# Residual seeded into the out-projection accumulators by identity matmuls, with the second RMS norm reading PSUM directly

A Trainium2 kernel in raw Bass, reviewed for correctness before it was run.

## The reference

~~~python
import math
import jax, jax.numpy as jnp
from jax import lax
import numpy as np
D_MODEL = 1024
BATCH = 1
SEQ = 256
DEPTH = 1
NSA_HEADS = 8
NSA_KV_HEADS = 2
NSA_HEAD_DIM = 64
CMP_BLOCK = 32
CMP_STRIDE = 16
CMP_HIDDEN = 256
SEL_BLOCK = 64
SEL_TOPK = 8
WINDOW = 512
Q_BLOCK = 64
FORCE_BONUS = 1e4
GLA_HEADS = 4
GLA_KEY_DIM = 64
GLA_VAL_DIM = 128
GLA_CHUNK = 64
GLA_GATE_RANK = 16
GLA_TAU = 16.0
ROPE_THETA = 500000.0
ROPE_DIM = NSA_HEAD_DIM // 4
N_EXPERTS = 32
TOP_K = 4
D_FF = 1024
SWIGLU_LIMIT = 7.0
SWIGLU_ALPHA = 1.702
EXPERT_BLOCK = 256
EPS = 1e-6
NEG_INF = -1e30
NSA_WIDTH = NSA_HEADS * NSA_HEAD_DIM
NSA_KV_WIDTH = NSA_KV_HEADS * NSA_HEAD_DIM
GLA_KEY_WIDTH = GLA_HEADS * GLA_KEY_DIM
GLA_WIDTH = GLA_HEADS * GLA_VAL_DIM
IN_SIZES = (NSA_WIDTH, NSA_KV_WIDTH, NSA_KV_WIDTH, NSA_KV_WIDTH, NSA_KV_WIDTH, NSA_KV_WIDTH, NSA_KV_WIDTH,
            NSA_HEADS * 3, GLA_KEY_WIDTH, GLA_KEY_WIDTH, GLA_WIDTH, GLA_GATE_RANK, GLA_WIDTH)
IN_WIDTH = sum(IN_SIZES)
kernel_name = 'hybrid_nsa_gla_moe_block'
def rms_norm(t, g):
    tf = t.astype(jnp.float32)
    y = tf * lax.rsqrt(jnp.mean(tf * tf, axis=-1, keepdims=True) + EPS) * g.astype(jnp.float32)
    return y.astype(t.dtype)
def masked_softmax(s, mask):
    s = jnp.where(mask, s.astype(jnp.float32), NEG_INF)
    m = jnp.max(s, axis=-1, keepdims=True)
    p = jnp.exp(s - m) * mask
    den = jnp.sum(p, axis=-1, keepdims=True)
    return p / jnp.where(den > 0, den, 1.0)
def apply_partial_rope(t, positions):
    half = ROPE_DIM // 2
    inv_freq = jnp.exp(-math.log(ROPE_THETA) * jnp.arange(0, ROPE_DIM, 2, dtype=jnp.float32) / ROPE_DIM)
    ang = positions.astype(jnp.float32)[..., None] * inv_freq
    cos = jnp.cos(ang)[:, :, None, :]
    sin = jnp.sin(ang)[:, :, None, :]
    tf = t.astype(jnp.float32)
    x1 = tf[..., :half]
    x2 = tf[..., half:ROPE_DIM]
    out = jnp.concatenate([x1 * cos - x2 * sin, x2 * cos + x1 * sin, tf[..., ROPE_DIM:]], axis=-1)
    return out.astype(t.dtype)
def compress_blocks(t, pos_emb, w1, w2):
    B, S, Hk, dh = t.shape
    n_cmp = (S - CMP_BLOCK) // CMP_STRIDE + 1
    blk_idx = jnp.arange(n_cmp)[:, None] * CMP_STRIDE + jnp.arange(CMP_BLOCK)[None, :]
    tb = t[:, blk_idx] + pos_emb[None, None, :, None, :]
    tb = tb.transpose(0, 1, 3, 2, 4).reshape(B, n_cmp, Hk, CMP_BLOCK * dh)
    return jax.nn.silu(tb @ w1) @ w2
def nsa_mixer(q, k_c, v_c, k_s, v_s, k_w, v_w, gate_logits, positions, q_norm_g, k_norm_g,
              cmp_pos_k, cmp_w1_k, cmp_w2_k, cmp_pos_v, cmp_w1_v, cmp_w2_v):
    B, S = q.shape[0], q.shape[1]
    Hk = NSA_KV_HEADS
    G = NSA_HEADS // Hk
    dh = NSA_HEAD_DIM
    scale = dh ** -0.5
    kv = lambda t: t.reshape(B, S, Hk, dh)
    q = rms_norm(q.reshape(B, S, NSA_HEADS, dh), q_norm_g)
    q_rot = apply_partial_rope(q, positions)
    qg = q.reshape(B, S, Hk, G, dh)
    t_idx = jnp.arange(S)
    kc = rms_norm(compress_blocks(kv(k_c), cmp_pos_k, cmp_w1_k, cmp_w2_k), k_norm_g[0])
    vc = compress_blocks(kv(v_c), cmp_pos_v, cmp_w1_v, cmp_w2_v)
    n_cmp = kc.shape[1]
    cmp_start = jnp.arange(n_cmp) * CMP_STRIDE
    mask_c = (cmp_start + CMP_BLOCK - 1)[None, :] <= t_idx[:, None]
    s_c = jnp.einsum('bskgd,bnkd->bkgsn', qg, kc) * scale
    p_c = masked_softmax(s_c, mask_c)
    o_cmp = jnp.einsum('bkgsn,bnkd->bskgd', p_c.astype(vc.dtype), vc)
    n_sel = S // SEL_BLOCK
    k_sel = min(SEL_TOPK, n_sel)
    j = jnp.arange(n_sel)
    overlap = ((cmp_start[None, :] < (j[:, None] + 1) * SEL_BLOCK) &
               (cmp_start[None, :] + CMP_BLOCK > j[:, None] * SEL_BLOCK)).astype(jnp.float32)
    imp = jnp.einsum('bkgsn,jn->bksj', p_c, overlap)
    cur = t_idx // SEL_BLOCK
    valid = j[None, :] <= cur[:, None]
    forced = (j[None, :] == 0) | (j[None, :] == cur[:, None]) | (j[None, :] == cur[:, None] - 1)
    score = jnp.where(valid, imp + jnp.where(forced, FORCE_BONUS, 0.0), NEG_INF)
    _, sel_idx = lax.top_k(score, k_sel)
    ks = apply_partial_rope(rms_norm(kv(k_s), k_norm_g[1]), positions)
    ks_blocks = ks.reshape(B, n_sel, SEL_BLOCK, Hk, dh).transpose(0, 3, 1, 2, 4)
    vs_blocks = kv(v_s).reshape(B, n_sel, SEL_BLOCK, Hk, dh).transpose(0, 3, 1, 2, 4)
    kw = apply_partial_rope(rms_norm(kv(k_w), k_norm_g[2]), positions).transpose(0, 2, 1, 3)
    vw = kv(v_w).transpose(0, 2, 1, 3)
    pad = ((0, 0), (0, 0), (WINDOW, 0), (0, 0))
    kw_pad = jnp.pad(kw, pad)
    vw_pad = jnp.pad(vw, pad)
    n_qb = S // Q_BLOCK
    q_blocks = q_rot.reshape(B, n_qb, Q_BLOCK, Hk, G, dh).swapaxes(0, 1)
    idx_blocks = sel_idx.reshape(B, Hk, n_qb, Q_BLOCK, k_sel).transpose(2, 0, 1, 3, 4)
    b_ix = jnp.arange(B)[:, None, None, None]
    h_ix = jnp.arange(Hk)[None, :, None, None]
    def block_attn(args):
        c, qb, ib = args
        tq = c * Q_BLOCK + jnp.arange(Q_BLOCK)
        kg = ks_blocks[b_ix, h_ix, ib]
        vg = vs_blocks[b_ix, h_ix, ib]
        s = jnp.einsum('bqkgd,bkqnld->bkgqnl', qb, kg) * scale
        kpos = ib[..., None] * SEL_BLOCK + jnp.arange(SEL_BLOCK)
        m = (kpos <= tq[None, None, :, None, None])[:, :, None]
        shp = s.shape
        p = masked_softmax(s.reshape(shp[:4] + (k_sel * SEL_BLOCK,)),
                           m.reshape(B, Hk, 1, Q_BLOCK, k_sel * SEL_BLOCK)).reshape(shp)
        o_sel = jnp.einsum('bkgqnl,bkqnld->bqkgd', p.astype(vg.dtype), vg)
        kwin = lax.dynamic_slice_in_dim(kw_pad, c * Q_BLOCK, Q_BLOCK + WINDOW, axis=2)
        vwin = lax.dynamic_slice_in_dim(vw_pad, c * Q_BLOCK, Q_BLOCK + WINDOW, axis=2)
        jpos = c * Q_BLOCK - WINDOW + jnp.arange(Q_BLOCK + WINDOW)
        mw = (jpos[None, :] <= tq[:, None]) & (jpos[None, :] > tq[:, None] - WINDOW) & (jpos[None, :] >= 0)
        s_w = jnp.einsum('bqkgd,bkjd->bkgqj', qb, kwin) * scale
        p_w = masked_softmax(s_w, mw)
        o_win = jnp.einsum('bkgqj,bkjd->bqkgd', p_w.astype(vwin.dtype), vwin)
        return o_sel, o_win
    o_sel, o_win = lax.map(block_attn, (jnp.arange(n_qb), q_blocks, idx_blocks))
    o_sel = o_sel.swapaxes(0, 1).reshape(B, S, Hk, G, dh)
    o_win = o_win.swapaxes(0, 1).reshape(B, S, Hk, G, dh)
    gates = jax.nn.sigmoid(gate_logits.astype(jnp.float32)).reshape(B, S, Hk, G, 3).astype(o_cmp.dtype)
    o = gates[..., 0:1] * o_cmp + gates[..., 1:2] * o_sel + gates[..., 2:3] * o_win
    return o.reshape(B, S, NSA_WIDTH)
def gla_mixer(q, k, v, gate_lr, r, w_gate, b_gate, norm_g):
    B, S = q.shape[0], q.shape[1]
    H, dk, dv, C = GLA_HEADS, GLA_KEY_DIM, GLA_VAL_DIM, GLA_CHUNK
    n_ch = S // C
    f32 = jnp.float32
    log_a = jax.nn.log_sigmoid((gate_lr @ w_gate + b_gate).astype(f32)) / GLA_TAU
    def to_chunks(t, d):
        return t.astype(f32).reshape(B, n_ch, C, H, d).transpose(0, 3, 1, 2, 4)
    qf = to_chunks(q, dk) * (dk ** -0.5)
    kf = to_chunks(k, dk)
    vf = to_chunks(v, dv)
    b = jnp.cumsum(to_chunks(log_a, dk), axis=3)
    b_last = b[:, :, :, -1:, :]
    q_dec = qf * jnp.exp(b)
    k_dec = kf * jnp.exp(-b)
    k_state = kf * jnp.exp(b_last - b)
    causal = jnp.tril(jnp.ones((C, C), dtype=bool))
    attn = jnp.where(causal, jnp.einsum('bhncd,bhnsd->bhncs', q_dec, k_dec), 0.0)
    o_intra = jnp.einsum('bhncs,bhnse->bhnce', attn, vf)
    u = jnp.einsum('bhnsd,bhnse->bhnde', k_state, vf)
    decay = jnp.exp(b_last[:, :, :, 0, :])
    def step(state, inp):
        d, u_n = inp
        return d[..., None] * state + u_n, state
    _, s_prev = lax.scan(step, jnp.zeros((B, H, dk, dv), f32),
                         (decay.transpose(2, 0, 1, 3), u.transpose(2, 0, 1, 3, 4)))
    s_prev = s_prev.transpose(1, 2, 0, 3, 4)
    o_inter = jnp.einsum('bhncd,bhnde->bhnce', q_dec, s_prev)
    o = (o_intra + o_inter).transpose(0, 2, 3, 1, 4).reshape(B, S, H, dv)
    o = rms_norm(o, norm_g).reshape(B, S, GLA_WIDTH)
    return (o * jax.nn.silu(r.astype(f32))).astype(q.dtype)
def clamped_swiglu(h):
    x_glu = jnp.minimum(h[..., :D_FF], SWIGLU_LIMIT)
    x_lin = jnp.clip(h[..., D_FF:], -SWIGLU_LIMIT, SWIGLU_LIMIT)
    return x_glu * jax.nn.sigmoid(SWIGLU_ALPHA * x_glu) * (x_lin + 1.0)
def moe_ffn(h, w_router, b_router, w_gate_up, b_gate_up, w_down, b_down):
    B, S, D = h.shape
    xf = h.reshape(-1, D)
    M = xf.shape[0]
    logits = (xf @ w_router + b_router).astype(jnp.float32)
    top_vals, top_idx = lax.top_k(logits, TOP_K)
    gate = jax.nn.softmax(top_vals, axis=-1)
    A = M * TOP_K
    flat_e = top_idx.reshape(-1)
    flat_tok = jnp.arange(A, dtype=jnp.int32) // TOP_K
    order = jnp.argsort(flat_e)
    sorted_e = flat_e[order]
    sorted_tok = flat_tok[order]
    counts = jnp.zeros((N_EXPERTS,), jnp.int32).at[flat_e].add(1)
    padded = (counts + EXPERT_BLOCK - 1) // EXPERT_BLOCK * EXPERT_BLOCK
    start = jnp.cumsum(counts) - counts
    pend = jnp.cumsum(padded)
    pstart = pend - padded
    dest = pstart[sorted_e] + (jnp.arange(A, dtype=jnp.int32) - start[sorted_e])
    n_blocks = -(-(A + N_EXPERTS * (EXPERT_BLOCK - 1)) // EXPERT_BLOCK)
    R = n_blocks * EXPERT_BLOCK
    xs = jnp.zeros((R, D), xf.dtype).at[dest].set(xf[sorted_tok])
    block_e = jnp.minimum(jnp.searchsorted(pend, jnp.arange(n_blocks) * EXPERT_BLOCK, side='right'),
                          N_EXPERTS - 1)
    def expert_block(args):
        xb, e = args
        hgu = xb @ w_gate_up[e] + b_gate_up[e]
        return clamped_swiglu(hgu) @ w_down[e] + b_down[e]
    ys = lax.map(expert_block, (xs.reshape(n_blocks, EXPERT_BLOCK, D), block_e)).reshape(R, D)
    y_sorted = ys[dest] * gate.reshape(-1)[order][:, None].astype(ys.dtype)
    out = jax.ops.segment_sum(y_sorted, sorted_tok, num_segments=M)
    return out.reshape(B, S, D)
def setup_inputs(seed: int = 0) -> dict:
    key = jax.random.key(seed)
    ks = jax.random.split(key, 24)
    f32 = jnp.float32
    L = DEPTH
    dh = NSA_HEAD_DIM
    def nrm(k, shape, scale):
        return jax.random.normal(k, shape, f32) * scale
    x = nrm(ks[0], (BATCH, SEQ, D_MODEL), 1.0)
    offsets = jax.random.randint(ks[1], (BATCH, 1), 0, 1024, dtype=jnp.int32)
    positions = offsets + jnp.arange(SEQ, dtype=jnp.int32)[None, :]
    return {
        'x': x,
        'positions': positions,
        'norm1_g': 1.0 + nrm(ks[2], (L, D_MODEL), 0.02),
        'w_in': nrm(ks[3], (L, D_MODEL, IN_WIDTH), D_MODEL ** -0.5),
        'nsa_q_norm_g': 1.0 + nrm(ks[4], (L, dh), 0.02),
        'nsa_k_norm_g': 1.0 + nrm(ks[5], (L, 3, dh), 0.02),
        'cmp_pos_k': nrm(ks[6], (L, CMP_BLOCK, dh), 0.02),
        'cmp_w1_k': nrm(ks[7], (L, CMP_BLOCK * dh, CMP_HIDDEN), (CMP_BLOCK * dh) ** -0.5),
        'cmp_w2_k': nrm(ks[8], (L, CMP_HIDDEN, dh), CMP_HIDDEN ** -0.5),
        'cmp_pos_v': nrm(ks[9], (L, CMP_BLOCK, dh), 0.02),
        'cmp_w1_v': nrm(ks[10], (L, CMP_BLOCK * dh, CMP_HIDDEN), (CMP_BLOCK * dh) ** -0.5),
        'cmp_w2_v': nrm(ks[11], (L, CMP_HIDDEN, dh), CMP_HIDDEN ** -0.5),
        'gla_w_gate': nrm(ks[12], (L, GLA_GATE_RANK, GLA_KEY_WIDTH), GLA_GATE_RANK ** -0.5),
        'gla_b_gate': nrm(ks[13], (L, GLA_KEY_WIDTH), 0.1),
        'gla_norm_g': 1.0 + nrm(ks[14], (L, GLA_VAL_DIM), 0.02),
        'w_out': nrm(ks[15], (L, NSA_WIDTH + GLA_WIDTH, D_MODEL), (NSA_WIDTH + GLA_WIDTH) ** -0.5),
        'norm2_g': 1.0 + nrm(ks[16], (L, D_MODEL), 0.02),
        'w_router': nrm(ks[17], (L, D_MODEL, N_EXPERTS), D_MODEL ** -0.5),
        'b_router': nrm(ks[18], (L, N_EXPERTS), 0.01),
        'w_gate_up': nrm(ks[19], (L, N_EXPERTS, D_MODEL, 2 * D_FF), D_MODEL ** -0.5),
        'b_gate_up': nrm(ks[20], (L, N_EXPERTS, 2 * D_FF), 0.01),
        'w_down': nrm(ks[21], (L, N_EXPERTS, D_FF, D_MODEL), D_FF ** -0.5),
        'b_down': nrm(ks[22], (L, N_EXPERTS, D_MODEL), 0.01),
    }
def reference(x, positions, norm1_g, w_in, nsa_q_norm_g, nsa_k_norm_g, cmp_pos_k, cmp_w1_k, cmp_w2_k,
              cmp_pos_v, cmp_w1_v, cmp_w2_v, gla_w_gate, gla_b_gate, gla_norm_g, w_out, norm2_g,
              w_router, b_router, w_gate_up, b_gate_up, w_down, b_down):
    split_points = [int(p) for p in np.cumsum(IN_SIZES)[:-1]]
    for l in range(DEPTH):
        h = rms_norm(x, norm1_g[l])
        proj = h @ w_in[l]
        (nq, nkc, nvc, nks, nvs, nkw, nvw, ngate, gq, gk, gv, glr, gr) = jnp.split(proj, split_points, axis=-1)
        nsa_out = nsa_mixer(nq, nkc, nvc, nks, nvs, nkw, nvw, ngate, positions, nsa_q_norm_g[l], nsa_k_norm_g[l],
                            cmp_pos_k[l], cmp_w1_k[l], cmp_w2_k[l], cmp_pos_v[l], cmp_w1_v[l], cmp_w2_v[l])
        gla_out = gla_mixer(gq, gk, gv, glr, gr, gla_w_gate[l], gla_b_gate[l], gla_norm_g[l])
        x = x + jnp.concatenate([nsa_out, gla_out], axis=-1) @ w_out[l]
        h2 = rms_norm(x, norm2_g[l])
        x = x + moe_ffn(h2, w_router[l], b_router[l], w_gate_up[l], b_gate_up[l], w_down[l], b_down[l])
    return x
_drawn_inputs = setup_inputs
def setup_inputs(seed=0):
    import zlib
    import numpy as np
    out = dict(_drawn_inputs(seed))
    spreads = {}
    factors = {'nsa_q_norm_g': 4.544,
     'nsa_k_norm_g': 4.645,
     'cmp_pos_k': 8.0,
     'gla_norm_g': 2.667,
     'b_gate_up': 8.0,
     'b_down': 8.0,
     'cmp_pos_v': 3.745}
    for name, (base, spread) in spreads.items():
        noise = np.random.default_rng([zlib.crc32(name.encode()), seed]).standard_normal(out[name].shape)
        drawn = base * np.exp(spread * noise) if base else spread * noise
        out[name] = __import__('jax').numpy.asarray(drawn.astype(out[name].dtype))
    for name, factor in factors.items():
        out[name] = (out[name] * factor).astype(out[name].dtype)
    return out
~~~

## The kernel before

This version passed the check below.

Parts that the change does not touch are left out, as marked.

~~~python
import math
import numpy as np
import concourse.bass as bass
from concourse import mybir
from contextlib import ExitStack
F32 = mybir.dt.float32
F32R = mybir.dt.float32r
I32 = mybir.dt.int32
ALU = mybir.AluOpType
ACT = mybir.ActivationFunctionType
AX = mybir.AxisListType
P = 128
S, D = 256, 1024
NT = S // P
DK = D // P
DH = 64
HKV, G = 2, 4
HQ = HKV * G
NCMP, CST, CBL = 15, 16, 32
HID = 256
HKO = 32
NCW = HKO + NCMP
GH, DV, CH = 4, 128, 64
GTAU = 16.0
E, TOPK, FF = 32, 4, 1024
CAP = 64
ROUNDS = S // CAP
EPS = 1e-6
NEG = -1e30
SCALE = DH ** -0.5
THETA, RD = 500000.0, 16
LIMIT, ALPHA = 7.0, 1.702
IN_PIECES = [(0, 512), (512, 1024), (1024, 1304), (1304, 1816), (1816, 2328), (2328, 2856)]
NF = len(IN_PIECES) + 4
NSLOT = 6
SLOTW = [max([512] + [b - a for a, b in IN_PIECES[i::NSLOT]]) * DK for i in range(NSLOT)]
PIECES = 6
UP_COLS = [0, FF, 512, FF + 512]
UNITS = [(0, 1), (2, 3), (4, 5), (6,)]
NU = len(UNITS)
NV = NU - 1
SPLIT = sum(len(u) for u in UNITS)
RING = 2
PROJ = [("q", 0, 512), ("kv", 512, 512), ("w", 1024, 280), ("gqk", 1304, 512), ("gv", 1816, 512),
        ("glr", 2328, 16), ("gr", 2344, 512)]
GROUPS = [(br, ti, h) for br in range(2) for ti in range(NT) for h in range(HKV)]
PROJ_BANKS = [4, 5, 6, 7, 4, 5, 6, 7, 5, 6, 7, 5, 6, 7]
PT_BANKS = (2, 3)
O_BANKS = [(5, 6), (7, 5)]
N_SMALL = 14
N_CONST = 20
FILLER = -3e38
MAGIC = 12582912.0
TWO_PI = (6.28125, 0.0019340515136718750, 2 * math.pi - 6.28125 - 0.0019340515136718750)
PI32 = 3.1415925
def decoder_layer(nc, x, positions, norm1_g, w_in, nsa_q_norm_g, nsa_k_norm_g, cmp_pos_k, cmp_w1_k, cmp_w2_k,
# ... lines 57 to 59 left out
    with ctx:
        place = [(nc.sbuf_base + 31) // 32 * 32]
        def at(name, shape, dt, offset):
            return nc.alloc_sbuf_tensor_at(name, shape, dt, offset=offset)
        def sb(name, shape, dt=F32):
            words = int(np.prod(shape[1:]))
            t = at(name, shape, dt, place[0])
            place[0] += (words * 4 + 31) // 32 * 32
            return t
        stage = [sb(f"stage{i}", [P, SLOTW[i]]) for i in range(NSLOT)]
        ident = sb("ident", [P, P])
        ones = sb("ones", [P, P])
        stack_i = sb("stack_i", [P, CAP])
# ... lines 73 to 98 left out
        place[0] = shared
        xr = sb("xr", [P, NT, D])
        xn_at = place[0]
        xn = sb("xn", [P, NT, D])
        xt_at = place[0]
        xt = sb("xt", [P, DK, S])
        rr = sb("rr", [P, NT, 12, DH])
        kv = sb("kv", [P, NT, 512])
        gt = sb("gt", [P, NT, 24])
        glr = sb("glr", [P, NT, 16])
        gqk = sb("gqk", [P, NT, 512])
        gv_at = place[0]
        gv = sb("gv", [P, NT, 512])
        gr = sb("gr", [P, NT, 512])
        sq_at = place[0]
        sq = sb("sq", [P, NT, 12, DH])
        qt_at = place[0]
# ... lines 116 to 150 left out
        poss = sb("poss", [P, NT], I32)
        invf = sb("invf", [P, RD // 2])
        rope = sb("rope", [P, 5, NT, RD // 2])
        posl = sb("posl", [16, 2, P])
        post = sb("post", [P, 2, 16])
        kct = sb("kct", [P, NCMP])
        dect = sb("dect", [P, 2, 4])
        st = sb("st", [P, 800])
        assert place[0] <= nc.sbuf_usable_end, (place[0], nc.sbuf_usable_end)
        assert loop_end <= loga_at
        g1b = at("g1b", [P, D], F32, sq_at)
        junk = at("junk", [P, D], F32, qt_at)
        kx = at("kx", [P, 2, HKV, P], F32, xt_at)
        tb = at("tb", [P, 2, 16, NCW], F32, xt_at + 2048)
        g2b = at("g2b", [P, D], F32, xt_at)
        x1 = at("x1", [P, 2, 512], F32, sq_at)
        bdn = at("bdn", [E, D], F32, a_at)
        pb = at("pb", [P, 2, G * S], F32, xn_at)
        ot = at("ot", [P, DK, S], F32, xn_at)
        sta = at("sta", [P, 2, 3, DV], F32, sq_at)
        sgr = at("sgr", [P, NT, 512], F32, en_at)
        gsq = at("gsq", [P, NT, 512], F32, loga_at)
        brow = at("brow", [E, 2 * FF], F32, pt_at)
        h2t = at("h2t", [P, DK, S], F32, qt_at)
        gtt = at("gtt", [E, S], F32, pt_at)
        h2 = at("h2", [P, NT, D], F32, gv_at)
        h2s = at("h2s", [P, NT, 2, D], F32R, loga_at)
        yout = at("yout", [P, NT, D], F32, loga_at)
        pcs = at("pcs", [P, NT, G, DH], F32, sq_at + 4096)
        rtmp = at("rtmp", [P, 4, 12, RD // 2], F32, hid_at)
        otmp = at("otmp", [P, G * DH], F32, sq_at + 3072)
        otmp2 = at("otmp2", [P, NT, G * DH], F32, en_at)
        osum = rr[:, :, 0:HQ, :]
        go = gqk
        qd, kd, kstate = gqk[:, :, 0:256], en, es
        banks = [ctx.enter_context(nc.psum_tensor(f"bank{i}", [P, 512], F32)) for i in range(8)]
        t_bank, x_bank = banks[6], banks[7]
# ... lines 188 to 195 left out
                v = v.rearrange("p (a b c) -> p a b c", b=shape[1], c=shape[2])
            return v
        ms_x, rs_x, nw_x = stc(NT), stc(NT), stc(NT)
        ms_r, rs_r, nw_r = stc(NT, 12), stc(NT, 12), stc(NT, 12)
        ms_k, rs_k, nw_k = stc(1), stc(1), stc(1)
        ms_g, rs_g, nw_g = stc(NT, GH), stc(NT, GH), stc(NT, GH)
        ms_y, rs_y, nw_y = stc(NT), stc(NT), stc(NT)
        ms2 = stc(NT, 2)
        gsig = stc(NT, 24)
        cmax, cden = stc(NT, HQ), stc(NT, HQ)
        smax, sden, scoef = stc(8, G), stc(8, G), stc(8, G)
        lg, lgm = stc(NT, E + TOPK), stc(NT, E + TOPK)
        top, msk, gate, lgr = stc(NT, 8), stc(NT, E), stc(NT, E), stc(NT, E)
        gsum, ntop, cnts = stc(NT), stc(NT), stc(E)
        s = {n: ctx.enter_context(nc.semaphore("s_" + n)) for n in (
            "oc_read dec_full x1 x_added sqy rs_fine rsx_fine bdn "
            "proj_full h_full wo_full x g1 rounds block_full wl wl_pool yout out const hid g2 pv_full brow small act rope "
            "sin xt_full xt proj kx_full kx post_full post qt_full qt glrt_full glrt z_full absz e1 qr_full qrt "
            "sigh b_full bexp dec esd es ht_full hidt qdt_full qdt kct_full kct u_full sgr csub cexp pct_full pct "
            "pt_full pts nmax pexp ot_full ot h2 h2hi h2t_full h2t bias_full bias ntop gexp gt_full gtt unit_free "
            "wh xfill x_free merged gu comb hb yh yl sigm actf ahi dve ms_x xn ms_r rn tb qr_ready loga qd "
            "kc_full kcn ms_k at_full ats sta o_full go ms_g glaout cs_full csc pc oc_full osum_c sc_full soft "
            "pv_read osum ms_y h2s rt_full msk gate pos_full t_free loopdve a_hl onehot pgr pgw gslot rs_x rs_r "
            "rs_k rs_g rs_y stage0 stage1 stage2 stage3 stage4 stage5 ").split()}
        def split_k(w):
            return w.rearrange("(k p) n -> p k n", p=P)
        def slot(i, width):
            return stage[i % NSLOT][:, 0:DK * width].rearrange("p (k n) -> p k n", k=DK)
        def front_slot(i):
            if i < len(IN_PIECES):
                return slot(i, IN_PIECES[i][1] - IN_PIECES[i][0])
# ... lines 227 to 243 left out
        def front_used(eng, i):
# ... lines 245 to 248 left out
            else:
                eng.wait_ge(s["wo_full"], NT * (i - len(IN_PIECES) - 1))
        block = ctx.enter_context(nc.Block())
        @block.sync
        def _(sp):
            for ti in range(NT):
                sp.dma_start(xr[:, ti, :], x[0, ti * P:(ti + 1) * P, :]).then_inc(s["x"], 16)
            sp.dma_start(g1b[:], norm1_g[0].partition_broadcast(P)).then_inc(s["g1"], 16)
            for i in range(NF):
# ... lines 258 to 285 left out
        def _(pool):
# ... lines 287 to 291 left out
            def select(t, compare_op, fill, base, pattern, mult):
                step(nc.gpsimd.affine_select(out=t, in_=t, compare_op=compare_op, fill=fill, base=base,
                                             pattern=pattern, channel_multiplier=mult))
            step(nc.gpsimd.memset(ident[:], 0.0))
            select(ident[:], ALU.not_equal, 1.0, 0, [[-1, P]], 1)
            small = [
                (poss[:], positions[0].rearrange("(t p) -> p t", p=P)),
# ... lines 299 to 312 left out
            for dst, src in small:
                pool.dma_start(dst, src, allow_slow_non_contiguous=True).then_inc(s["small"], 16)
            assert len(small) == N_SMALL
            step(nc.gpsimd.memset(glrt[:], 1.0))
# ... lines 317 to 334 left out
            pool.wait_ge(s["hid"], 2)
            pool.dma_start(g2b[:], norm2_g[0].partition_broadcast(P)).then_inc(s["g2"], 16)
            pool.wait_ge(s["oc_full"], 2)
            pool.dma_start(brow[:], b_gate_up[0]).then_inc(s["brow"], 16)
            pool.wait_ge(s["bias_full"], 1)
            pool.dma_start(bdn[:], b_down[0]).then_inc(s["bdn"], 16)
            def split_low(it, j):
                ks = UNITS[-1]
# ... lines 343 to 352 left out
        def _(act):
# ... lines 354 to 374 left out
            def evac_one(n, name, width, ti):
# ... lines 376 to 382 left out
                elif name == "kv":
                    scaled(kv[:, ti, 0:256], b[:, 0:256])
                    scaled(rr[:, ti, HQ:HQ + 2, :], b[:, 256:384].rearrange("p (h d) -> p h d", h=2))
                    last = scaled(kv[:, ti, 256:384], b[:, 384:512])
                elif name == "w":
                    scaled(rr[:, ti, HQ + 2:HQ + 4, :], b[:, 0:128].rearrange("p (h d) -> p h d", h=2))
                    scaled(kv[:, ti, 384:512], b[:, 128:256])
                    last = scaled(gt[:, ti, :], b[:, 256:280])
                else:
                    dst = {"gqk": gqk, "gv": gv, "glr": glr, "gr": gr}[name]
                    last = scaled(dst[:, ti, :], b[:, 0:width])
                last.then_inc(s["proj"], 1)
# ... lines 395 to 410 left out
            rstd("x", ms_x, rs_x)
            act.wait_ge(s["rsx_fine"], 1)
            proj_evac(0, 4)
            act.wait_ge(s["rope"], 1)
# ... lines 415 to 469 left out
            nc.scalar.activation(es[:], es[:], ACT.Exp).then_inc(s["es"], 1)
            act.wait_ge(s["dec_full"], 1)
            nc.scalar.activation(dect[:], banks[7][:, 0:8].rearrange("p (h c) -> p h c", h=2), ACT.Exp)\
                .then_inc(s["dec"], 1)
# ... lines 474 to 493 left out
                nc.scalar.copy(ot[:, 4 + 2 * q:6 + 2 * q, :], banks[4 + q][:].rearrange("p (k t) -> p k t", k=2))\
                    .then_inc(s["ot"], 1)
            act.wait_ge(s["csub"], 1)
            for h in range(HKV):
                v = pcs[:, :, :, h * HKO:h * HKO + NCMP]
                nc.scalar.activation(v, v, ACT.Exp, scale=SCALE).then_inc(s["cexp"], 1)
            for ti in range(NT):
                act.wait_ge(s["pct_full"], ti + 1)
                nc.scalar.copy(pt[0:DH, 0, ti * 512:(ti + 1) * 512], banks[6 + ti][0:DH, :]).then_inc(s["pct"], 1)
            for q in range(2):
                act.wait_ge(s["ot_full"], q + 3)
                nc.scalar.copy(ot[:, 2 * q:2 * q + 2, :], banks[6 + q][:].rearrange("p (k t) -> p k t", k=2))\
                    .then_inc(s["ot"], 1)
            def square(q):
                m, ti = q // 2, q % 2
                act.wait_ge(s["x1"], q + 1)
                nc.scalar.activation((kv, gqk)[m][:, ti, :], x1[:, q % 2, :], ACT.Square,
                                     accum_out=ms2[:, ti, m:m + 1]).then_inc(s["sqy"], 1)
            def h2t_evac(q):
                m, ti = q // 2, q % 2
                act.wait_ge(s["h2t_full"], q + 1)
                nc.scalar.copy(h2t[:, 4 * m:4 * m + 4, ti * P:(ti + 1) * P],
                               banks[4 + q][:].rearrange("p (k t) -> p k t", k=4)).then_inc(s["h2t"], 1)
            square(0)
            square(1)
            h2t_evac(0)
            square(2)
            h2t_evac(1)
            square(3)
            h2t_evac(2)
            rstd("y", ms_y, rs_y)
            h2t_evac(3)
            act.wait_ge(s["rs_fine"], 1)
            for ti in range(NT):
                nc.scalar.activation(h2s[:, ti, 0, :], h2[:, ti, :], ACT.Copy, scale=rs_y[:, ti:ti + 1])\
                    .then_inc(s["h2hi"], 1)
            act.wait_ge(s["ntop"], 1)
# ... lines 531 to 569 left out
                    gather_evac(it * 3 + 3, 0)
                split_high(it, 5, 2)
                act_half(it, 1)
                if not last:
                    split_high(it + 1, 0, 0, 2)
                    gather_evac(it * 3 + 4, 1)
                act.wait_ge(s["xfill"], it * 3 + (3 if last else 5))
                act.wait_ge(s["yl"], it * 2 + 2)
                nc.scalar.copy(gslot[:], x_bank[:, S:S + 1]).then_inc(s["gslot"], 1)
                nc.scalar.copy(pgt[:], x_bank[:, 0:S]).then_inc(s["x_free"], 1)
                down_high(it, 0)
                if not last:
                    split_high(it + 1, 0, 2)
                    split_high(it + 1, 1)
                down_high(it, 1)
            act.wait_ge(s["x_added"], 4)
            split_high(0, 0)
            split_high(0, 1, 0, 3)
            gather_evac(1, 0, x_bank)
            gather_evac(2, 1, t_bank)
            act.wait_ge(s["gt_full"], 1)
            nc.scalar.copy(gtt[:], banks[5][0:E, 256:256 + S]).then_inc(s["gtt"], 1)
            split_high(0, 1, 3)
            act.wait_ge(s["rounds"], 1)
            last_step = act.value_load(rounds_i[0:1, 0:1], min_val=E - 1, max_val=ROUNDS * E - 1)
            with act.Fori(0, last_step) as it:
                body(it, False)
            body(last_step, True)
        @block.vector
        def _(dve):
            n_dve = [0]
            V = nc.vector
# ... lines 602 to 628 left out
            for ti in range(NT):
                V.tensor_tensor(xn[:, ti, :], xr[:, ti, :], g1b[:], ALU.mult).then_inc(s["xn"], 1)
            for ti in range(NT):
                link(V.tensor_tensor_reduce(out=junk[:], in0=xr[:, ti, :], in1=xr[:, ti, :], scale=1.0, scalar=0.0,
                                            op0=ALU.mult, op1=ALU.add, accum_out=ms_x[:, ti:ti + 1]))
            V.tensor_scalar(ms_x, ms_x, 1.0 / D, EPS, ALU.mult, ALU.add).then_inc(s["ms_x"], 1)
            dve.wait_ge(s["ms_x"], 1)
            newton("x", ms_x, rs_x, nw_x, s["rsx_fine"])
            for i in range(RD // 2):
                last = V.memset(invf[:, i:i + 1], float(np.exp(np.float32(-math.log(THETA)) * np.float32(2 * i) / np.float32(RD))))
# ... lines 639 to 744 left out
            V.tensor_tensor(es[:], es[:], banks[5][:].rearrange("p (t n) -> p t n", t=NT), ALU.subtract)\
                .then_inc(s["esd"], 1)
            V.tensor_tensor(kd[:], gqk[:, :, 256:512], en[:], ALU.mult)
            V.scalar_tensor_tensor(out=qd, in0=qd, scalar=SCALE, in1=eb[:], op0=ALU.mult, op1=ALU.mult)\
                .then_inc(s["qd"], 1)
            soft(5)
            gather_out(4)
            dve.wait_ge(s["es"], 1)
            V.tensor_tensor(kstate[:], gqk[:, :, 256:512], es[:], ALU.mult).then_inc(s["qd"], 1)
            soft(6)
            gather_out(5)
# ... lines 756 to 836 left out
            for h in range(HKV):
                dve.wait_ge(s["oc_full"], h + 1)
                if h:
                    dve.wait_ge(s["osum_c"], NT * h)
                for ti in range(NT):
                    V.tensor_tensor(otmp2[:, ti].rearrange("p (g d) -> p g d", g=G),
                                    banks[4 + h][:, ti * 256:(ti + 1) * 256].rearrange("p (g d) -> p g d", g=G),
                                    bc(cden[:, ti, h * G:(h + 1) * G], DH), ALU.mult).then_inc(s["oc_read"], 1)
                dve.wait_ge(s["oc_read"], NT * (h + 1))
                for ti in range(NT):
                    o = osum[:, ti, h * G:(h + 1) * G, :]
                    V.tensor_tensor(o, o, otmp2[:, ti].rearrange("p (g d) -> p g d", g=G), ALU.add)\
                        .then_inc(s["osum_c"], 1)
            dve.wait_ge(s["g2"], 16)
            for q in range(4):
                m, ti = q // 2, q % 2
                dve.wait_ge(s["wo_full"], q + 1)
                if q >= 2:
                    dve.wait_ge(s["sqy"], q - 1)
                    dve.wait_ge(s["h2"], q - 1)
                cols = slice(512 * m, 512 * (m + 1))
                V.tensor_tensor(x1[:, q % 2, :], banks[2 * ti + m][:], xr[:, ti, cols], ALU.add).then_inc(s["x1"], 1)
                dve.wait_ge(s["x1"], q + 1)
                V.tensor_tensor(h2[:, ti, cols], x1[:, q % 2, :], g2b[:, cols], ALU.mult).then_inc(s["h2"], 1)
            dve.wait_ge(s["sqy"], 4)
            link(V.tensor_tensor(ms_y, ms2[:, :, 0], ms2[:, :, 1], ALU.add))
            V.tensor_scalar(ms_y, ms_y, 1.0 / D, EPS, ALU.mult, ALU.add).then_inc(s["ms_y"], 1)
            dve.wait_ge(s["ms_y"], 1)
            dve.wait_ge(s["h2"], 4)
            V.memset(token[:, 3:4], 0.0).then_inc(s["unit_free"], RING * NU)
            newton("y", ms_y, rs_y, nw_y, s["rs_fine"])
            def rows_low(ti):
                dve.wait_ge(s["h2hi"], ti + 1)
                V.scalar_tensor_tensor(out=h2s[:, ti, 1, :], in0=h2[:, ti, :], scalar=rs_y[:, ti:ti + 1],
                                       in1=h2s[:, ti, 0, :].bitcast(F32), op0=ALU.mult, op1=ALU.subtract)\
                    .then_inc(s["h2s"], 1)
            rows_low(0)
            dve.wait_ge(s["rt_full"], 1)
            V.memset(lg[:, :, E:], FILLER)
            for ti in range(NT):
# ... lines 877 to 973 left out
            with dve.Fori(0, last_step) as it:
                body(it, False)
            body(last_step, True)
            for ti in range(NT):
                dve.wait_ge(s["comb"], last_step * NT + NT + ti + 1)
# ... lines 979 to 981 left out
        def _(pe):
# ... lines 983 to 1078 left out
            for c in range(2):
                for ti in range(NT):
                    last = tp(banks[5][:, (2 * c + ti) * P:(2 * c + ti + 1) * P], kv[:, ti, c * P:(c + 1) * P], ident[:])
            last.then_inc(s["kx_full"], 1)
            pe.wait_ge(s["proj"], 13)
            pe.wait_ge(s["small"], 16 * N_SMALL)
            for c in range(2):
                last = tp(banks[6][:, 16 * c:16 * c + 16], posl[:, c, :], ident[0:16, 0:16])
            last.then_inc(s["post_full"], 1)
            scores(3)
            values(2)
            pe.wait_ge(s["proj"], 14)
            for ti in range(NT):
                last = tp(banks[7][0:16, ti * P:(ti + 1) * P], glr[:, ti, :], ident[:])
            last.then_inc(s["glrt_full"], 1)
            pe.wait_ge(s["glrt"], 1)
            pe.wait_ge(s["kx"], 4)
            for ti in range(NT):
                last = mm(banks[5][:, ti * 256:(ti + 1) * 256], glrt[:, ti * P:(ti + 1) * P], wgate[:], start=True, stop=True)
            last.then_inc(s["z_full"], 1)
            pe.wait_ge(s["post"], 1)
# ... lines 1100 to 1106 left out
            for ti in range(NT):
                mm(banks[5][:, ti * 256:(ti + 1) * 256], tri[:], loga[:, ti, :], start=True, stop=True)
                last = mm(banks[6][:, ti * 256:(ti + 1) * 256], blk[:], loga[:, ti, :], start=True, stop=True)
            last.then_inc(s["b_full"], 1)
            scores(5)
            values(4)
            pe.wait_ge(s["hid"], 2)
            for ti in range(NT):
                for hp in range(2):
                    last = mm(banks[7][:, hp * 4 + ti * 2:hp * 4 + ti * 2 + 2], loga[:, ti, hp * P:(hp + 1) * P],
                              blk[:, 0:P:CH], start=True, stop=True)
            last.then_inc(s["dec_full"], 1)
            pe.wait_ge(s["qd"], 1)
            for src, b in ((qd, banks[5]), (kd, banks[6])):
                for hp in range(2):
                    for ti in range(NT):
                        last = tp(b[:, hp * S + ti * P:hp * S + (ti + 1) * P], src[:, ti, hp * P:(hp + 1) * P], ident[:])
                last.then_inc(s["qdt_full"], 1)
            pe.wait_ge(s["hid"], 2)
            pe.wait_ge(s["dec"], 1)
            for c in range(2):
                for k in range(2):
                    last = tp(banks[7][:, (2 * c + k) * NCW:(2 * c + k + 1) * NCW], hid[:, c, k * P:(k + 1) * P],
                              ident[0:NCW, 0:NCW])
            last.then_inc(s["ht_full"], 1)
            scores(6)
            values(5)
            pe.wait_ge(s["qdt"], 2)
            for par in range(2):
                for ti in range(NT):
                    for hp in range(2):
                        last = mm(banks[5 + par][:, (2 * ti + hp) * P:(2 * ti + hp + 1) * P],
                                  kdt[par * 64:par * 64 + 64, hp, ti * P:(ti + 1) * P],
                                  qdt[par * 64:par * 64 + 64, hp, ti * P:(ti + 1) * P], start=True, stop=True)
                last.then_inc(s["at_full"], 1)
            pe.wait_ge(s["hidt"], 1)
# ... lines 1143 to 1148 left out
            pe.wait_ge(s["kcn"], 2)
            tp(banks[7][0:DH, 0:NCW], kcn[:], ident[0:NCW, 0:NCW]).then_inc(s["kct_full"], 1)
            pe.wait_ge(s["qd"], 2)
            for ci in range(3):
# ... lines 1153 to 1157 left out
                for hp in range(2):
                    last = mm(banks[5 + ci][:, hp * 256:(hp + 1) * 256], kstate[r:r + 64, ti, hp * P:(hp + 1) * P],
                              gv[r:r + 64, ti, hp * 256:(hp + 1) * 256], start=True, stop=True)
                last.then_inc(s["u_full"], 1)
            values(7)
            pe.wait_ge(s["sta"], 3)
            for ti in range(NT):
                for par in range(2):
# ... lines 1166 to 1169 left out
                    for hp in range(2):
                        h = 2 * hp + par
                        last = mm(b[:, hp * DV:(hp + 1) * DV], ats[:, par, ti, hp, :], gv[:, ti, h * DV:(h + 1) * DV],
                                  start=True, stop=True)
                        for j in range(2):
                            ci = 2 * ti + j
                            if ci:
                                last = mm(b[64 * j:64 * j + 64, hp * DV:(hp + 1) * DV],
                                          qdt[par * 64:par * 64 + 64, hp, ti * P + 64 * j:ti * P + 64 * j + 64],
                                          sta[par * 64:par * 64 + 64, hp, ci - 1, :], start=False, stop=True,
                                          skip_group_check=True)
                    last.then_inc(s["o_full"], 1)
            pe.wait_ge(s["kct"], 1)
            for h in range(HKV):
                pe.wait_ge(s["go"], h + 2)
                for ti in range(NT):
                    for g in range(G):
                        last = mm(banks[6 + h][:, ti * 64 + g * NCMP:ti * 64 + (g + 1) * NCMP],
                                  qt[h * DH:(h + 1) * DH, g, ti * P:(ti + 1) * P], kct[h * DH:(h + 1) * DH, :],
                                  start=True, stop=True)
                last.then_inc(s["cs_full"], 1)
            pe.wait_ge(s["nmax"], 8)
            pe.wait_ge(s["pts"], 8)
            def to_project(q, count):
                for kk in range(2):
                    for ti in range(NT):
                        k = 2 * q + kk
                        src = osum[:, ti, 2 * k:2 * k + 2, :] if k < 4 else go[:, ti, (k - 4) * P:(k - 3) * P]
                        last = tp(banks[4 + count][:, kk * S + ti * P:kk * S + (ti + 1) * P], src, ident[:])
                last.then_inc(s["ot_full"], 1)
            def project_out(q, first, end):
                m, ti = q // 2, q % 2
                i = len(IN_PIECES) + 2 + m
                front_arrived(pe, i)
                for k in range(first, end):
                    last = mm(banks[2 * ti + m][:], ot[:, k, ti * P:(ti + 1) * P], front_slot(i)[:, k, :],
                              start=k == 4, stop=True, skip_group_check=True)
                if first == 0:
                    last.then_inc(s["wo_full"], 1)
            pe.wait_ge(s["glaout"], 1)
            pe.wait_ge(s["pv_read"], 8)
            to_project(2, 0)
            to_project(3, 1)
            pe.wait_ge(s["ot"], 2)
            project_out(0, 4, DK)
            pe.wait_ge(s["pc"], 2)
            for ti in range(NT):
                for g in range(G):
                    last = tp(banks[6 + ti][0:DH, g * P:(g + 1) * P], pcs[:, ti, g, :], ident[:])
                last.then_inc(s["pct_full"], 1)
            project_out(1, 4, DK)
            pe.wait_ge(s["pct"], 2)
            for h in range(HKV):
                for ti in range(NT):
                    for g in range(G):
                        o = ti * 512 + g * P
                        last = mm(banks[4 + h][:, ti * 256 + g * DH:ti * 256 + (g + 1) * DH],
                                  pt[h * HKO:h * HKO + NCMP, 0, o:o + P], vcs[h * HKO:h * HKO + NCMP, :],
                                  start=True, stop=True)
                last.then_inc(s["oc_full"], 1)
            project_out(2, 4, DK)
# ... lines 1231 to 1235 left out
            def h2_transposed(q):
                m, ti = q // 2, q % 2
                pe.wait_ge(s["h2"], q + 1)
                for c in range(4):
                    last = tp(banks[4 + q][:, c * P:(c + 1) * P], h2[:, ti, 512 * m + c * P:512 * m + (c + 1) * P],
                              ident[:])
                last.then_inc(s["h2t_full"], 1)
            project_out(0, 0, 4)
            project_out(1, 0, 4)
            h2_transposed(0)
            project_out(2, 0, 4)
            h2_transposed(1)
            project_out(3, 0, 4)
            h2_transposed(2)
            pe.wait_ge(s["brow"], 16)
            pe.wait_ge(s["h2t"], 1)
            for k in range(2 * FF // P):
                last = tp(banks[4][:, k * E:(k + 1) * E], brow[:, k * P:(k + 1) * P], ident[0:E, 0:E])
            last.then_inc(s["bias_full"], 1)
            h2_transposed(3)
            def add_x(q):
                pe.wait_ge(s["x1"], q + 1)
                m, ti = q // 2, q % 2
                mm(banks[2 * ti + m][:], ident[:], xr[:, ti, 512 * m:512 * (m + 1)], start=False, stop=True,
                   skip_group_check=True).then_inc(s["x_added"], 1)
            for ti in range(NT):
                if ti:
                    add_x(0)
                pe.wait_ge(s["h2t"], 3 + ti)
                for k in range(DK):
                    last = mm(banks[5][:, ti * E:(ti + 1) * E], h2t[:, k, ti * P:(ti + 1) * P], wrt[:, k, :],
                              start=k == 0, stop=k == DK - 1)
            last.then_inc(s["rt_full"], 1)
            add_x(1)
            pe.wait_ge(s["msk"], 1)
            mm(banks[6][:, 0:E], stri[:], msk[:, 0, :], start=True, stop=True)
            mm(banks[6][:, E:2 * E], stri[:], msk[:, 1, :], start=True, stop=False)
            mm(banks[6][:, E:2 * E], ones[:], msk[:, 0, :], start=False, stop=True)
            mm(banks[7][:, 0:E], ones[:], msk[:, 0, :], start=True, stop=False)
            mm(banks[7][:, 0:E], ones[:], msk[:, 1, :], start=False, stop=True).then_inc(s["pos_full"], 1)
            add_x(2)
            add_x(3)
            def gated_bias(ti):
                for m in range(2):
                    mm(banks[2 * ti + m][:], gtt[:, ti * P:(ti + 1) * P], bdn[:, 512 * m:512 * (m + 1)],
                       start=False, stop=True, skip_group_check=True)
            def gather(fill, hots, half, bank=x_bank):
                if bank is x_bank:
                    pe.wait_ge(s["x_free"], fill)
                pe.wait_ge(s["onehot"], hots)
                for c in range(4):
                    k = 4 * half + c
                    for hl in range(2):
                        for ti in range(NT):
                            last = mm(bank[:, c * P + hl * CAP:c * P + (hl + 1) * CAP],
                                      h2s[:, ti, hl, k * P:(k + 1) * P], onehot[:, ti, :],
                                      start=ti == 0, stop=ti == NT - 1)
                last.then_inc(s["xfill"], 1)
            def block_products(it, j, lhs, first=0, end=NU):
# ... lines 1295 to 1303 left out
                for q, ks in list(enumerate(UNITS))[first:end]:
# ... lines 1305 to 1310 left out
                    for k in ks:
                        mm(bank, lhs[:, k, :], wh[:, j % RING, k, :], start=k == 0, stop=False)
                        last = mm(bank, lhs[:, k, :], wl[:, j % RING, k, :], start=False, stop=False)
                    last.then_inc(s["unit_free"], 1)
                if end < NU:
                    return
                for k in range(SPLIT, DK):
                    last = mm(bank, lhs[:, k, :].bitcast(F32), w[:, k, :], start=False, stop=k == DK - 1)
                last.then_inc(s["block_full"], 1)
            def merge(it, n):
# ... lines 1321 to 1323 left out
                for c in range(4):
                    o = ((n % 2) * 4 + c) * CAP
                    last = mm(t_bank[:, o:o + CAP], gu[:, n % 2, c * P:(c + 1) * P], stack_i[:], start=True, stop=True)
                last.then_inc(s["merged"], 1)
            def combine(it, ti):
                pe.wait_ge(s["yl"], it * 2 + 2)
                for m in range(2):
                    for part in (yh, yl):
                        last = mm(banks[2 * ti + m][:], pgt[:, ti * P:(ti + 1) * P],
                                  part[:, 512 * m:512 * (m + 1)], start=False, stop=True, skip_group_check=True)
                last.then_inc(s["comb"], 1)
            def slots(it, fill):
                pe.wait_ge(s["x_free"], fill)
                pe.wait_ge(s["pgw"], it + 1)
                for ti in range(NT):
                    tp(x_bank[:, ti * P:(ti + 1) * P], pgr[:, ti].rearrange("p a n -> p (a n)"), ident[:])
                for ti in range(NT):
                    last = mm(x_bank[:, S:S + 1], pgw[:, ti].rearrange("p a n -> p (a n)"), ones[:, 0:1],
# ... lines 1342 to 1361 left out
                block_products(it, 5, a_hl)
                if not last:
                    pe.wait_ge(s["x_free"], it * 3 + 6)
                    block_products(it + 1, 0, xs)
            gather(1, 1, 0)
            gather(2, 1, 1, t_bank)
            pe.wait_ge(s["gate"], 1)
            for ti in range(NT):
                last = tp(banks[5][0:E, 256 + ti * P:256 + (ti + 1) * P], gate[:, ti, :], ident[:])
            last.then_inc(s["gt_full"], 1)
            pe.wait_ge(s["bias"], 1)
            pe.wait_ge(s["x_free"], 3)
            block_products(0, 0, xs)
            pe.wait_ge(s["gtt"], 1)
            pe.wait_ge(s["bdn"], 16)
            gated_bias(0)
            gated_bias(1)
            pe.wait_ge(s["rounds"], 1)
            last_step = pe.value_load(rounds_i[0:1, 0:1], min_val=E - 1, max_val=ROUNDS * E - 1)
            with pe.Fori(0, last_step) as it:
                body(it, False)
            body(last_step, True)
            for ti in range(NT):
                combine(last_step + 1, ti)
def kernel(x, positions, norm1_g, w_in, nsa_q_norm_g, nsa_k_norm_g, cmp_pos_k, cmp_w1_k, cmp_w2_k,
           cmp_pos_v, cmp_w1_v, cmp_w2_v, gla_w_gate, gla_b_gate, gla_norm_g, w_out, norm2_g,
           w_router, b_router, w_gate_up, b_gate_up, w_down, b_down):
    import concourse.bacc as bacc
    from concourse.bass_utils import run_bass_kernel_spmd
    inputs = {
        "x": x, "positions": positions, "norm1_g": norm1_g, "w_in": w_in, "nsa_q_norm_g": nsa_q_norm_g,
# ... lines 1393 to 1397 left out
    }
    nc = bacc.Bacc("TRN2", target_bir_lowering=False, num_devices=1)
    arrays = {f"in_{n}": np.ascontiguousarray(a) for n, a in inputs.items()}
    aps = [nc.dram_tensor(n, a.shape, mybir.dt.from_np(a.dtype), kind="ExternalInput").ap() for n, a in arrays.items()]
    y = nc.dram_tensor("y", (1, S, D), F32, kind="ExternalOutput").ap()
# ... lines 1403 to 1406 left out
~~~

## The change

The residual `xr` is placed in PSUM banks 0-3 by four identity matmuls before the out-projection, and every `project_out` matmul then accumulates onto it. The banks therefore hold x + attention output as soon as `wo_full` counts. The scalar engine squares straight out of PSUM with the dead `xr` as scratch, and the vector engine forms `h2` straight out of PSUM. This removes the `x1` staging tile, the vector adds, the later `add_x` matmuls and the semaphores `x1` and `x_added`.

~~~diff
--- before.py
+++ after.py
@@ -162,9 +162,9 @@
         junk = at("junk", [P, D], F32, qt_at)
         kx = at("kx", [P, 2, HKV, P], F32, xt_at)
         tb = at("tb", [P, 2, 16, NCW], F32, xt_at + 2048)
         g2b = at("g2b", [P, D], F32, xt_at)
-        x1 = at("x1", [P, 2, 512], F32, sq_at)
+        sqx = xr
         bdn = at("bdn", [E, D], F32, a_at)
         pb = at("pb", [P, 2, G * S], F32, xn_at)
         ot = at("ot", [P, DK, S], F32, xn_at)
         sta = at("sta", [P, 2, 3, DV], F32, sq_at)
@@ -207,9 +207,9 @@
         lg, lgm = stc(NT, E + TOPK), stc(NT, E + TOPK)
         top, msk, gate, lgr = stc(NT, 8), stc(NT, E), stc(NT, E), stc(NT, E)
         gsum, ntop, cnts = stc(NT), stc(NT), stc(E)
         s = {n: ctx.enter_context(nc.semaphore("s_" + n)) for n in (
-            "oc_read dec_full x1 x_added sqy rs_fine rsx_fine bdn "
+            "oc_read dec_full sqy rs_fine rsx_fine bdn "
             "proj_full h_full wo_full x g1 rounds block_full wl wl_pool yout out const hid g2 pv_full brow small act rope "
             "sin xt_full xt proj kx_full kx post_full post qt_full qt glrt_full glrt z_full absz e1 qr_full qrt "
             "sigh b_full bexp dec esd es ht_full hidt qdt_full qdt kct_full kct u_full sgr csub cexp pct_full pct "
             "pt_full pts nmax pexp ot_full ot h2 h2hi h2t_full h2t bias_full bias ntop gexp gt_full gtt unit_free "
@@ -505,10 +505,10 @@
                 nc.scalar.copy(ot[:, 2 * q:2 * q + 2, :], banks[6 + q][:].rearrange("p (k t) -> p k t", k=2))\
                     .then_inc(s["ot"], 1)
             def square(q):
                 m, ti = q // 2, q % 2
-                act.wait_ge(s["x1"], q + 1)
-                nc.scalar.activation((kv, gqk)[m][:, ti, :], x1[:, q % 2, :], ACT.Square,
+                act.wait_ge(s["wo_full"], q + 1)
+                nc.scalar.activation(sqx[:, ti, 512 * m:512 * (m + 1)], banks[2 * ti + m][:], ACT.Square,
                                      accum_out=ms2[:, ti, m:m + 1]).then_inc(s["sqy"], 1)
             def h2t_evac(q):
                 m, ti = q // 2, q % 2
                 act.wait_ge(s["h2t_full"], q + 1)
@@ -581,9 +581,8 @@
                 if not last:
                     split_high(it + 1, 0, 2)
                     split_high(it + 1, 1)
                 down_high(it, 1)
-            act.wait_ge(s["x_added"], 4)
             split_high(0, 0)
             split_high(0, 1, 0, 3)
             gather_evac(1, 0, x_bank)
             gather_evac(2, 1, t_bank)
@@ -849,17 +848,11 @@
                         .then_inc(s["osum_c"], 1)
             dve.wait_ge(s["g2"], 16)
             for q in range(4):
                 m, ti = q // 2, q % 2
-                dve.wait_ge(s["wo_full"], q + 1)
-                if q >= 2:
-                    dve.wait_ge(s["sqy"], q - 1)
-                    dve.wait_ge(s["h2"], q - 1)
+                dve.wait_ge(s["sqy"], q + 1)
                 cols = slice(512 * m, 512 * (m + 1))
-                V.tensor_tensor(x1[:, q % 2, :], banks[2 * ti + m][:], xr[:, ti, cols], ALU.add).then_inc(s["x1"], 1)
-                dve.wait_ge(s["x1"], q + 1)
-                V.tensor_tensor(h2[:, ti, cols], x1[:, q % 2, :], g2b[:, cols], ALU.mult).then_inc(s["h2"], 1)
-            dve.wait_ge(s["sqy"], 4)
+                V.tensor_tensor(h2[:, ti, cols], banks[2 * ti + m][:], g2b[:, cols], ALU.mult).then_inc(s["h2"], 1)
             link(V.tensor_tensor(ms_y, ms2[:, :, 0], ms2[:, :, 1], ALU.add))
             V.tensor_scalar(ms_y, ms_y, 1.0 / D, EPS, ALU.mult, ALU.add).then_inc(s["ms_y"], 1)
             dve.wait_ge(s["ms_y"], 1)
             dve.wait_ge(s["h2"], 4)
@@ -1189,8 +1182,11 @@
                                   start=True, stop=True)
                 last.then_inc(s["cs_full"], 1)
             pe.wait_ge(s["nmax"], 8)
             pe.wait_ge(s["pts"], 8)
+            for ti in range(NT):
+                for m in range(2):
+                    mm(banks[2 * ti + m][:], ident[:], xr[:, ti, 512 * m:512 * (m + 1)], start=True, stop=True)
             def to_project(q, count):
                 for kk in range(2):
                     for ti in range(NT):
                         k = 2 * q + kk
@@ -1202,9 +1198,9 @@
                 i = len(IN_PIECES) + 2 + m
                 front_arrived(pe, i)
                 for k in range(first, end):
                     last = mm(banks[2 * ti + m][:], ot[:, k, ti * P:(ti + 1) * P], front_slot(i)[:, k, :],
-                              start=k == 4, stop=True, skip_group_check=True)
+                              start=False, stop=True, skip_group_check=True)
                 if first == 0:
                     last.then_inc(s["wo_full"], 1)
             pe.wait_ge(s["glaout"], 1)
             pe.wait_ge(s["pv_read"], 8)
@@ -1252,30 +1248,20 @@
             for k in range(2 * FF // P):
                 last = tp(banks[4][:, k * E:(k + 1) * E], brow[:, k * P:(k + 1) * P], ident[0:E, 0:E])
             last.then_inc(s["bias_full"], 1)
             h2_transposed(3)
-            def add_x(q):
-                pe.wait_ge(s["x1"], q + 1)
-                m, ti = q // 2, q % 2
-                mm(banks[2 * ti + m][:], ident[:], xr[:, ti, 512 * m:512 * (m + 1)], start=False, stop=True,
-                   skip_group_check=True).then_inc(s["x_added"], 1)
-            for ti in range(NT):
-                if ti:
-                    add_x(0)
+            for ti in range(NT):
                 pe.wait_ge(s["h2t"], 3 + ti)
                 for k in range(DK):
                     last = mm(banks[5][:, ti * E:(ti + 1) * E], h2t[:, k, ti * P:(ti + 1) * P], wrt[:, k, :],
                               start=k == 0, stop=k == DK - 1)
             last.then_inc(s["rt_full"], 1)
-            add_x(1)
             pe.wait_ge(s["msk"], 1)
             mm(banks[6][:, 0:E], stri[:], msk[:, 0, :], start=True, stop=True)
             mm(banks[6][:, E:2 * E], stri[:], msk[:, 1, :], start=True, stop=False)
             mm(banks[6][:, E:2 * E], ones[:], msk[:, 0, :], start=False, stop=True)
             mm(banks[7][:, 0:E], ones[:], msk[:, 0, :], start=True, stop=False)
             mm(banks[7][:, 0:E], ones[:], msk[:, 1, :], start=False, stop=True).then_inc(s["pos_full"], 1)
-            add_x(2)
-            add_x(3)
             def gated_bias(ti):
                 for m in range(2):
                     mm(banks[2 * ti + m][:], gtt[:, ti * P:(ti + 1) * P], bdn[:, 512 * m:512 * (m + 1)],
                        start=False, stop=True, skip_group_check=True)
@@ -1373,8 +1359,10 @@
             pe.wait_ge(s["x_free"], 3)
             block_products(0, 0, xs)
             pe.wait_ge(s["gtt"], 1)
             pe.wait_ge(s["bdn"], 16)
+            pe.wait_ge(s["h2"], 4)
+            pe.wait_ge(s["sqy"], 4)
             gated_bias(0)
             gated_bias(1)
             pe.wait_ge(s["rounds"], 1)
             last_step = pe.value_load(rounds_i[0:1, 0:1], min_val=E - 1, max_val=ROUNDS * E - 1)
~~~

## The check

The check is the build for the chip, then a run in the instruction-level simulator with its race detector on. The run must end, and the outputs must be finite and agree with the reference within bounds. The ways it can end:

A. it passes
B. a data race: two accesses to the same memory (SBUF, PSUM or DRAM) that nothing orders, a PSUM bank conflict among them
C. a semaphore race: a wait that different increments can meet, or an increment or clear that is not ordered with a wait and can change what the wait sees
D. deadlock or hang: instructions wait on each other for ever, whether the build finds the cycle, the simulator stops, or the run times out
E. NaN or inf turns up in an output or on the way
F. wrong values: finite, but they differ from the reference by more than the check allows
G. a read of memory that was never written or still holds another tile's data, or an access out of bounds
H. the build refuses the kernel: no space, an operand or instruction that the hardware rules do not allow, or a check of the builder such as low-precision accumulation
I. the chip stops the program with an error

## The review, before the run

**Banks 0-3 at the seed.** The new matmuls stand after `pe.wait_ge(s["nmax"], 8)` and `pe.wait_ge(s["pts"], 8)`, but before the waits on `glaout`, `pv_read` and `ot`, which used to precede the first write.
- `PT_BANKS = (2, 3)`. A score group of `G * S` = 1024 fp32 needs two banks, which leaves 0 and 1 for it.
- `values(7)` comes earlier on PE. It must already have waited for the last exponentials and the last `pt` copies.
- The GLA outputs fit `O_BANKS` = 5, 6, 7, 5. That agrees with `pe.wait_ge(s["go"], h + 2)` ahead of the writes to `banks[6 + h]`.
- The skipped waits on `glaout` and `pv_read` therefore guard banks 4 and 5 for `to_project`, not 0-3, and the one on `ot` guards what `project_out` reads.

**Accumulation flags.** Each seed covers all 512 columns and 128 partitions of its bank with `start=True`. After it, `project_out`, `gated_bias` and `combine` all use `start=False` there. Everything shown in between targets banks 4-7, so no later start clears these bits. Engine reads in mid-accumulation leave the bits alone, as the Trainium skill's PSUM page says. x enters exactly once, because `add_x` is gone.

**Reads of banks 0-3.** q = 0..3 maps to banks 0, 2, 1, 3.
- ACT waits `wo_full` >= q+1, and `wo_full` still gets four increments.
- DVE waits `sqy` >= q+1 before reading the same bank, so ACT and DVE never share a bank. Square q+1 meanwhile reads a different one.
- The next PE write is `gated_bias`, behind `pe.wait_ge(s["h2"], 4)` and `pe.wait_ge(s["sqy"], 4)`. Both final counts are 4.

**`xr` as scratch.**
- PE reads it in the seeds, which precede `wo_full` in PE order. ACT overwrites it only after `wo_full`.
- DVE now reads it only in the first norm.
- The DMA load reaches PE through the DVE's early wait and the long chain after it.
- No declared alias sits on `xr`, and the old `add_x` read it even later, so its contents are still intact at the seed.

**Loop buffers over `xr`.** The expert buffers share this region, and `act.wait_ge(s["x_added"], 4)` before `split_high(0, 0)` is gone.
- PE's last read of `xr` is now ordered by `wo_full`.
- ACT's own square writes precede its `wh` writes by the chain `sqy` → DVE → `ms_y` → `rstd("y", ...)`, so the same-engine rewrite is ordered too.
- DVE writers have waited for `sqy` = 4. The low halves written by DVE and Pool need `wh` first.

**Side effects of the removed wait.** This place deserves the least trust. `x_added` = 4 also placed ACT after the position matmuls, and so after `msk`.
- ACT still waits for `h2t_full` = 4, `rs_fine` and `ntop`. `ntop` depends on the router logits, so reads of `ot`, `g2b`, `brow` and `h2t` are finished.
- What PE reads between `rt_full` and the old `add_x(3)` is `stri`, `ones` and `msk`. `msk` lives in `st`, beyond `loop_end`. `ones` is declared with the persistent tiles; the line that declares `stri` is left out.
- The second `rows_low` reads `h2` at `gv_at`, about 38 KiB into the shared region. It could matter only if it stands between `ntop` and `msk` and a ring buffer written by ACT or Pool covers it. The hidden lines do not settle this. The initial `unit_free` grant comes before any `rows_low`, which suggests the rings never relied on `x_added` for `h2`.

**Deadlock.** `project_out(0,0,4)` → `square(0)` → `h2` → `h2_transposed(0)` → `h2t_evac(0)`. For q = 1, 2 and 3 the order also matches on PE, ACT and DVE: `square(2)` needs `project_out(2)`, which waits behind only `h2_transposed(0)`. No cycle appears.

**Statistics.** `ms2` is read after `sqy` = 4. That wait is now the one at q = 3, so dropping the separate wait is harmless.

**Numerics.** The identity product is fp32, as `add_x` was. Only the summation order changes, at rounding level, so a router flip is unlikely.

**Names.** No use of `x1` or `x_added` remains in the visible code. A leftover in hidden lines would stop the build.

Chances: A 88%, B 5%, C 1%, D 1%, E 0.5%, F 2%, G 0.5%, H 1.5%, I 0.5%.

Forecast: A

## The result

The version passed the check.

## Which parts matter

Each of these was run through the same check:

- the change without its part at lines 1193 to 1206 (from `def to_project(q, count):`) of the kernel before: gave wrong values ("output 0 (1, 256, 1024): relative error 6.722e-01 (under 2e-2 is asked for); farthest at (0, 166, 736): 0.6033173203468323 for 6.107889175415039")

## Why

The change puts x into the sum once, at the start. It holds because every seed write comes before the accumulation and every later matmul shown into banks 0-3 adds to it.

**The seed and its flags.** PE issues `mm(banks[2 * ti + m][:], ident[:], xr[:, ti, 512 * m:512 * (m + 1)], start=True, stop=True)` four times, once per bank, over all 128 partitions and 512 columns. `project_out` then runs with `start=False`, as `gated_bias` and `combine` already did.

One run bears on this pair. With lines 1193 to 1206 as they were before, there are no seeds, `start=k == 4` is back, and `add_x` is still gone. The check then gave a relative error of 6.722e-01, with 0.603 against 6.108 at the farthest point. That fits a residual that never enters the sum: the final output and the input of the second norm both lack x. The run reverts seed and flag together, so it does not separate them.

Two slips next to it, both not run:
- Seeds with `start=k == 4` kept. The k = 4 matmul would clear the bank's written-bits and overwrite x.
- `start=False` without seeds. The first product would add to whatever earlier work left in the bank wherever the bits are set.

**Earlier users of banks 0-3.** The seeds stand after `pe.wait_ge(s["nmax"], 8)` and `pe.wait_ge(s["pts"], 8)`, and after `values(7)` in PE order. The lines that free the last score banks are partly left out. The pass under the race detector says that the order suffices in that run.

**One reader per bank.** ACT reads the bank of piece q (`banks[2 * ti + m]`) after `act.wait_ge(s["wo_full"], q + 1)`. DVE reads the same bank only after `dve.wait_ge(s["sqy"], q + 1)`, so the two reads of one bank follow each other. Had DVE kept its old wait on `wo_full`, both engines could have read one bank × quadrant at once, which the PSUM page of the Trainium skill counts as a collision (not run). The new wait also covers `ms2`: at q = 3 it demands `sqy` = 4 before DVE adds the two halves.

**The next PE write.** `gated_bias` follows `pe.wait_ge(s["h2"], 4)` and `pe.wait_ge(s["sqy"], 4)`. PE has in fact already waited for `h2` = 4 inside `h2_transposed(3)`, and the fourth `h2` increment needs `sqy` = 4. By that reading the two new waits repeat an order that exists. No run left them out.

**`xr` as scratch.** PE reads `xr` in the seeds, before the matmuls that raise `wo_full`. ACT overwrites a piece only after `wo_full`. Keeping `add_x` would have been wrong: x is already in the sum, and `xr` would hold squares by then, so squares would be added to it (not run).

**The removed wait.** `act.wait_ge(s["x_added"], 4)` had kept ACT's first loop-buffer writes behind PE's last read of `xr`. That read is now earlier than `wo_full`, and ACT reaches `split_high(0, 0)` only after its own squares, `rstd("y", ms_y, rs_y)` and `ntop`.

Not settled: which expert buffers lie over `xr` or `h2`, since those lines are left out, and whether any other part of the change is needed on its own.

## On a chip

The pass covers one simulated run and says nothing of time on the chip. The chip does not guard the written-bits, so a flag mistake shows only as wrong numbers, and one bank × quadrant must not be touched by two engines at once; both rest on the skill's PSUM page. By the code, each seed covers its whole bank and `sqy` separates the two readers; nothing shown is a run on a chip.

## The review in hindsight

The forecast was right. The deciding step was the flag trace: "Each seed covers all 512 columns and 128 partitions of its bank with `start=True`. After it, `project_out`, `gated_bias` and `combine` all use `start=False` there", together with "x enters exactly once, because `add_x` is gone". The run without the seed and flag part bears out that these lines carry the residual.

One step was right but could have gone further. The review says of banks 0-3: "The next PE write is `gated_bias`, behind `pe.wait_ge(s["h2"], 4)` and `pe.wait_ge(s["sqy"], 4)`". It names those two new waits. PE also runs `h2_transposed(3)` earlier, and its `pe.wait_ge(s["h2"], q + 1)` already asks for `h2` = 4, which in turn needs `sqy` = 4. This strengthens the conclusion and does not change it.

The place it trusted least, the loop buffers after the removed `x_added` wait, was closed only in part, since it turns on left-out lines. The race detector reported nothing there.

## What to carry to other kernels

When a term moves from the end of a PSUM accumulation to its start, change the seed and the start flag of what follows together, and count how often the term enters: with the old adds gone and this pair put back as it was before, the run gave wrong values, as a lost residual would. Check that the seed covers every column and partition that later matmuls add to, since the chip does not guard these bits. When two engines come to read a PSUM bank directly, chain the second reader to the first one's semaphore, because reads against reads collide too.
